# A change to a kernel

A Trainium2 kernel in raw Bass. Each change is traced through the code before it is run; then its result is given, and at the end why.

## The inputs

From the reference program:

~~~python
D_MODEL = 1024
BATCH = 1
SEQ = 256
DEPTH = 2
RMS_EPS = 1e-6
Q_BLOCK = 128
NEG_INF = -1e30
T5_BUCKETS = 32
T5_MAX_EXACT = T5_BUCKETS // 2
T5_MAX_DISTANCE = 1024
DIFF_HEADS = 4
DIFF_HEAD_DIM = 64
DIFF_QK_WIDTH = DIFF_HEADS * 2 * DIFF_HEAD_DIM
DIFF_V_WIDTH = DIFF_HEADS * 2 * DIFF_HEAD_DIM
MOBA_HEADS = 4
MOBA_HEAD_DIM = 128
MOBA_BLOCK = 256
MOBA_TOPK = 3
MOBA_Q_CHUNK = 32
MOBA_WIDTH = MOBA_HEADS * MOBA_HEAD_DIM
MLA_HEADS = 8
MLA_Q_RANK = 256
MLA_KV_RANK = 128
MLA_NOPE_DIM = 64
MLA_ROPE_DIM = 32
MLA_V_DIM = 64
MLA_WIDTH = MLA_HEADS * MLA_V_DIM
ROPE_THETA = 10000.0
N_BRANCH = 3
BRANCH_WIDTH = 512
N_BIAS_HEADS = DIFF_HEADS + MOBA_HEADS
D_FF = 4 * D_MODEL
IN_SPLITS = (DIFF_QK_WIDTH, DIFF_QK_WIDTH, DIFF_V_WIDTH,
             MOBA_WIDTH, MOBA_WIDTH, MOBA_WIDTH,
             MLA_Q_RANK, MLA_KV_RANK, MLA_ROPE_DIM,
             N_BRANCH * D_MODEL)
IN_OFFSETS = tuple(sum(IN_SPLITS[:i + 1]) for i in range(len(IN_SPLITS) - 1))
def setup_inputs(seed=0):
    out = dict(first_inputs(seed))
    for name, value in second_inputs(seed + 1).items():
        if name != "x":
            out[name + "_2"] = value
    return out
def setup_inputs(seed=0):
    import zlib
    import numpy as np
    out = dict(_drawn_inputs(seed))
    spreads = {}
    factors = {'mla_q_norm': 6.193,
     'mla_kv_norm': 3.008,
     'dn_a_log_2': 5.673,
     'dn_norm_2': 64.0,
     'rk_w2_2': 8.0,
     'rk_a0_2': 4.594,
     'rk_k_k_2': 24.247,
     'rk_k_a_2': 9.051,
     'rk_ln_w_2': 64.0,
     'rk_ln_b_2': 64.0,
     'hy_conv_b_2': 8.0,
     'hy_ffn_b1_2': 7.375,
     'hy_ffn_b2_2': 5.408,
     'hy_ffn_b3_2': 5.146,
     'hy_ffn_freq_2': 8.0,
     'hy_deltas_2': 5.603,
     'ple_norm_2': 4.477,
     'ln_g_2': 4.058,
     'ln_b_2': 3.922}
    for name, (base, spread) in spreads.items():
        noise = np.random.default_rng([zlib.crc32(name.encode()), seed]).standard_normal(out[name].shape)
        drawn = base * np.exp(spread * noise) if base else spread * noise
        out[name] = jnp.asarray(drawn.astype(out[name].dtype))
    for name, factor in factors.items():
        out[name] = (out[name] * factor).astype(out[name].dtype)
    return out
~~~

## The kernel

This version passes the check below. Parts that the changes do not touch are left out, as marked.

~~~python
import math
import numpy as np
import concourse.bass as bass
from concourse import mybir
from concourse.alu_op_type import AluOpType as ALU
FP32 = mybir.dt.float32
FP32R = mybir.dt.float32r
INT32 = mybir.dt.int32
ACT = mybir.ActivationFunctionType
AX = mybir.AxisListType
P = 128
S = 256
# ... lines 13 to 50 left out
SLOTS = 4
AHEAD = 2
PIECE = 2048
LINES = 256
# ... lines 55 to 109 left out
    out["reverse"] = (p + c == P - 1)
    out["minus_t"] = tiles(-np.linspace(0.0, 1.0, S, dtype=f32)[:, None])
    out["not_first"] = np.where(p == 0, NEG, 0.0)
    tl = np.linspace(0.0, 1.0, S, dtype=f32)[:, None]
    fb = np.linspace(1e-4, 15, 16, dtype=f32)[None, :]
    an = (f32(2.0 * math.pi / S) * np.arange(S, dtype=f32)[:, None] * fb).astype(f32)
    feats = np.zeros((P, S))
    feats[:HY_EMB] = np.concatenate([tl, np.cos(an), -np.sin(an)], -1).T
    out["feats"] = feats
    stage = lambda name: ("all" if name in ("ident", "ones", "pairs", "head_sel") else
                          "first" if name in ("flip", "causal", "bucket", "inv_freq", "lam") else
                          "even" if name[:4] in ("same", "unit", "sele", "side", "rk_m", "stri", "leve") else "odd")
    return {which: {name: np.ascontiguousarray(v, dtype=f32) for name, v in out.items() if stage(name) == which}
            for which in ("all", "first", "even", "odd")}
def offsets(sets):
    out, most, start = {}, 0, 0
    for which, tables in sets.items():
        at = start
        for name, a in tables.items():
            out[name] = (at, a.shape[1])
            at += a.shape[1]
        if which == "all":
            start = at
        most = max(most, at + (N_BIAS * SCORE_W + 8 if which == "first" else 0))
    return out, most
def split(ap, *dims):
    if len(dims) == 1:
        return ap
    names = "abcde"[:len(dims)]
    return ap.rearrange(f"p ({' '.join(names)}) -> p {' '.join(names)}", **dict(zip(names, dims)))
class Signal:
    def __init__(self, counts, nc, name, step=1):
        self.counts, self.name, self.sem, self.step, self.n = counts, name, nc.alloc_semaphore(name), step, 0
        counts.signals[name] = self
    def __call__(self, *event):
        self.n += self.step
        self.same(*event)
        return self.sem, self.step
    def same(self, *event):
        if event:
            assert event not in self.counts.made, event
            self.counts.made[event] = (self.name, self.n)
class Engine(Signal):
    def __init__(self, counts, nc, name, engine):
        super().__init__(counts, nc, name)
        self.engine, self.passed = engine, {}
    def wait_ge(self, *events):
        for event in events:
            name, value = (self.name, self.n) if event is self else self.counts.value(event)
            if value > self.passed.get(name, 0):
                self.passed[name] = value
                self.engine.wait_ge(self.counts.signals[name].sem, value)
class Counts:
    def __init__(self, first=None):
        self.first, self.made, self.signals, self.banks = first, {}, {}, {}
    def value(self, event):
        if event in self.made:
            return self.made[event]
        return self.first.made[event] if self.first else ("", 0)
    def bank(self, use):
        return self.first.banks[use] if self.first else 0
class Kernel:
    def __init__(self, nc, dram, table_at, table_words, counts):
        self.nc, self.dram, self.table_at, self.counts = nc, dram, table_at, counts
        self.T = Engine(counts, nc, "tensor_done", nc.tensor)
        self.V = Engine(counts, nc, "vector_done", nc.vector)
        self.A = Engine(counts, nc, "scalar_done", nc.scalar)
        self.G = Engine(counts, nc, "gpsimd_done", nc.gpsimd)
        self.SP = Engine(counts, nc, "sync_done", nc.sync)
        self.slot_loaded = [Signal(counts, nc, f"slot{j}_loaded", 16) for j in range(SLOTS)]
        self.x_loaded, self.skew_loaded, self.cols_loaded, self.small_loaded, self.rows_loaded, self.scratch_stored, self.out_stored = [
            Signal(counts, nc, name, 16) for name in ("x_loaded", "skew_loaded", "cols_loaded", "small_loaded", "rows_loaded",
                                                      "scratch_stored", "out_stored")]
        self.tables_loaded, self.pre_loaded, self.post_loaded = [
            Signal(counts, nc, name, 16) for name in ("tables_loaded", "pre_loaded", "post_loaded")]
        words = (nc.sbuf_usable_end - nc.sbuf_base) // 4 - 64
        self.words = words
        nc.alloc_sbuf_tensor("memory", [P, words], FP32)
        self.origin = nc.sbuf_base - 4 * words
        assert self.origin % 32 == 0
        self.top = self.places = 0
# ... lines 191 to 197 stand in the diff
        self.pieces, self.piece, self.held = [], {}, {}
        self.cut_high = self.cut_low = self.loaded = 0
    def take(self, *dims):
        n = int(np.prod(dims))
        at = -(-self.top // 8) * 8
        self.top = at + n
        assert self.top <= self.words, (self.top, self.words)
        return split(self.words_at(at, n), *dims)
    def words_at(self, at, n, dtype=FP32, name=None):
        self.places += 1
        return self.nc.alloc_sbuf_tensor_at(name or f"place{self.places}", [P, n], dtype, offset=self.origin + 4 * at)[:]
    def start_at(self, past):
        self.top += (past - self.origin - 4 * self.top) % LINES // 4
    def take_parts(self, name, *dims, past=LINES // 4):
        n = int(np.prod(dims))
        parts = []
        for part in ("high", "low"):
            self.start_at(past)
            self.top += n
            assert self.top <= self.words
            parts.append(split(self.words_at(self.top - n, n, FP32R, f"{name}_{part}"), *dims))
        return tuple(parts)
    def table(self, name):
        at, n = self.table_at[name]
        return self.tables[:, at:at + n]
    def inclusive(self, d):
        return self.table(f"rk_mask{d}")[:, P:2 * P]
    def strict(self, d):
        return self.table(f"rk_mask{d}")[:, 2 * P:3 * P]
    def claim(self, *use, bank=None, warm=0):
        if bank is None:
            bank = self.turn % self.ring
            self.turn += 1
        if self.bank_use[bank] is not None:
            self.T.wait_ge(("free", *self.bank_use[bank]))
        self.bank_use[bank] = use
        self.counts.banks[use] = bank
        for _ in range(warm):
            self.nc.tensor.matmul(self.banks[bank][:, 0:P], self.table("ident"), self.table("ident"), start=True, stop=True)
        return self.banks[bank]
    def bank(self, *use):
        return self.banks[self.counts.bank(use)]
    def plan(self, name, dims, src):
        self.piece[name] = len(self.pieces)
        self.pieces.append((dims, src))
    def hold(self, name, *events):
        self.held[self.piece[name]] = events
    def blank(self):
        self.pieces.append(None)
    def columns(self, name, w, first, n=S):
        self.plan(name, (KT, n), w[:, :, first:first + n])
    def rows(self, name, w, tile, tiles, first, n):
        self.plan(name, (tiles, n), w[:, tile:tile + tiles, first:first + n])
    def by_rows(self, name, w, first, n=WB):
        for half in range(2):
            self.rows((*name, half), w, half * KT // 2, KT // 2, first, n)
    def size(self, p):
        return int(np.prod(self.pieces[p][0]))
    def halves(self, p):
        n = self.size(p)
        half = n // 2 // 128 * 128
        return ((0, half), (half, n)) if half else ((0, n),)
    def load_piece(self):
        p, nc, SP = self.loaded, self.nc, self.SP
        self.loaded += 1
        if self.pieces[p] is None:
            return
        dims, src = self.pieces[p]
        before = [q for q in range(p % SLOTS, p, SLOTS) if self.pieces[q] is not None]
        if before:
            SP.wait_ge(("used", before[-1]))
        SP.wait_ge(*self.held.get(p, ()))
        slot = p % SLOTS
        nc.sync.dma_start(split(self.raw[slot][:, 0:self.size(p)], *dims), src).then_inc(*self.slot_loaded[slot]("loaded", p))
    def load_up_to(self, name):
        while self.loaded <= self.piece[name]:
            self.load_piece()
    def load_beyond(self, name):
        last = min(self.piece[name] + 1 + SLOTS, len(self.pieces))
        while self.loaded < last:
            self.load_piece()
    def high_of_next(self):
# ... lines 280 to 285 left out
        high = self.cut[p % SLOTS][0]
        A.wait_ge(("loaded", p))
        for j, (lo, hi) in enumerate(self.halves(p)):
            nc.scalar.activation(high[:, lo:hi], self.raw[p % SLOTS][:, lo:hi], ACT.Copy).then_inc(*A("high", p, j))
    def low_of_next(self):
# ... lines 291 to 296 left out
        high, low = self.cut[p % SLOTS]
        for j, (lo, hi) in enumerate(self.halves(p)):
            V.wait_ge(("high", p, j))
            nc.vector.tensor_tensor(low[:, lo:hi], self.raw[p % SLOTS][:, lo:hi], high[:, lo:hi].bitcast(FP32),
# ... lines 301 to 308 left out
    def weights(self, name, *dims):
# ... lines 310 to 312 left out
        return p, [split(part[:, 0:n], *dims) for part in self.cut[p % SLOTS]]
# ... lines 314 to 318 left out
    def pair(self, use, piece, xT, ready, kt=KT, bank=None, warm=0):
        T = self.T
        b = self.claim(*use, bank=bank, warm=warm)
        p, w = self.weights(piece, kt, S)
# ... lines 323 to 329 left out
    def token_major(self, use, pieces, xT, n, ready):
# ... lines 331 to 333 left out
        for name, m in pieces:
            p, w = self.weights(name, m, n)
# ... lines 336 to 349 left out
    def token_tile(self, use, pieces, t, xT, n, ready, last):
        T = self.T
        for half in range(len(pieces)):
            parts = pieces[half]
            b, k0, kt = self.claim(*use, half, t), 0, sum(m for _, m in parts)
            for name, m in parts:
                p, w = self.weights(name, m, n)
# ... lines 357 to 443 left out
class FirstPlaces:
    def __init__(self, k, x):
# ... lines 446 to 455 left out
        self.hT = k.take_parts("hT", KT, S)
# ... lines 457 to 470 left out
        self.branchT = k.take_parts("branchT", 3 * 4, S)
# ... lines 472 to 477 left out
        self.lowT = k.take_parts("lowT", 3, S)
# ... lines 479 to 585 left out
def by_tiles_tensor(k, f, name, ready, between=None):
    T = k.T
    for t in range(TT):
        b = k.claim(*name, t, warm=6 if between and t == 0 else 0)
        for j, (part, m) in enumerate(k.halves_of(name)):
            if between and (t, j) == (0, 1):
                between()
            p, w = k.weights(part, m, WB)
# ... lines 594 to 649 left out
def queries_tensor(k, f, l):
    T = k.T
    p, uq = k.weights(("uq", l), 2, 768)
# ... lines 653 to 667 left out
def keys_tensor(k, f, l):
    nc, T = k.nc, k.T
    p, ukv = k.weights(("ukv", l), 2 * WB)
# ... lines 671 to 693 left out
def gate_tensor(k, f, l, n):
    T = k.T
    b = k.claim("gate", l, n, bank=6 + n % 2)
    p, w = k.weights(("gate", l, n), KT, S)
# ... lines 698 to 706 left out
def branch_tensor(k, f, l, g, half):
    T = k.T
    p, w = k.weights(("branch", l, g, half), 4, WB)
# ... lines 710 to 799 left out
def mlp_tensor(k, f, l):
    nc, T = k.nc, k.T
    acc = [k.claim("mlp", l, t, half, bank=2 * t + half) for t in range(TT) for half in range(2)]
    for i in range(TURNS):
# ... lines 804 to 806 left out
        for t, j in [(t, j) for t in range(TT) for j in range(2)] if end else [(None, j) for j in range(2)]:
            p, w = k.weights(("down", l, i, j), 2, D)
# ... lines 809 to 883 left out
        at, cut = t * D + half * WB, slice(half * WB, (half + 1) * WB)
# ... lines 885 to 902 left out
        at, cut = t * D + half * WB, slice(half * WB, (half + 1) * WB)
# ... lines 904 to 1206 left out
        cut, n = slice(half * WB, (half + 1) * WB), 48 + 2 * t + half
# ... lines 1208 to 1411 left out
class ClosePlaces:
    def __init__(self, k, i, x, mixed, hT, free_at):
# ... lines 1414 to 1420 left out
        self.pT = k.take_parts(f"pT{i}", TT, S)
# ... lines 1422 to 1454 left out
def close_tensor(k, i, c, meanwhile=None):
# ... lines 1456 to 1461 left out
    for half in range(2):
        banks = {t: k.claim("ple_gate", i, half, t) for t in CLOSE_ORDER[i]}
        for j, (name, m) in enumerate(k.halves_of(("ple_gate", i, half))):
            p, w = k.weights(name, m, WB)
# ... lines 1466 to 1482 left out
    cut = slice(half * WB, (half + 1) * WB)
# ... lines 1484 to 1501 left out
        cut = slice(half * WB, (half + 1) * WB)
# ... lines 1503 to 1551 left out
        cut = slice(half * WB, (half + 1) * WB)
# ... lines 1553 to 1589 left out
        cut = slice(half * WB, (half + 1) * WB)
# ... lines 1591 to 1601 left out
        cut = slice(half * WB, (half + 1) * WB)
# ... lines 1603 to 1620 left out
class EvenPlaces:
    def __init__(self, k, x):
# ... lines 1623 to 1625 left out
        k.start_at(LINES // 4)
        m_at = k.top
        self.hT = k.take_parts("hT_even", KT, S)
# ... lines 1629 to 1669 left out
        k.top = k.slots_at + 2 * 2 * PIECE
# ... lines 1671 to 1673 left out
        assert k.top == k.slots_at + SLOTS * 2 * PIECE
# ... lines 1675 to 1729 left out
def silu_tensor(k, e, which):
    T = k.T
    banks = [k.claim("silu", which, t, bank=6 + t) for t in range(TT)]
    for half in range(2):
        p, w = k.weights(("silu", which, half), KT // 2, WB)
# ... lines 1735 to 1742 left out
def shifted_tensor(k, e):
    T = k.T
    for n in range(7):
        b = k.claim("shifted", n, bank=6 + n % 2)
        p, w = k.weights(("shifted", n), KT, S)
# ... lines 1748 to 1885 left out
        cut = slice(c * P, (c + 1) * P)
# ... lines 1887 to 1917 left out
        cut, tag = slice(c * P, (c + 1) * P), ("dn", d, step)
# ... lines 1919 to 2020 left out
    cut, tag = slice(c * P, (c + 1) * P), ("rk", d, step)
# ... lines 2022 to 2037 left out
    d, step, cut, tag, M, values = sums_of_unit(k, e, n)
# ... lines 2039 to 2049 left out
    d, step, cut, tag, M, values = sums_of_unit(k, e, n)
# ... lines 2051 to 2059 left out
    d, step, cut, tag, M, values = sums_of_unit(k, e, n)
# ... lines 2061 to 2068 left out
    d, step, cut, tag, M, values = sums_of_unit(k, e, n)
# ... lines 2070 to 2085 left out
    cut, tag = slice(c * P, (c + 1) * P), ("rk", d, step)
# ... lines 2087 to 2154 left out
        cut = slice(t * P, (t + 1) * P)
# ... lines 2156 to 2700 left out
        cut = slice(h * P, (h + 1) * P)
# ... lines 2702 to 2708 left out
        cut = slice(h * P, (h + 1) * P)
# ... lines 2710 to 2933 left out
class OddPlaces:
    def __init__(self, k, x, even_close):
# ... lines 2936 to 2938 left out
        self.hT = k.take_parts("hT_odd", KT, S)
# ... lines 2940 to 2959 left out
        assert k.top <= k.slots_at + 2 * 2 * PIECE
# ... lines 2961 to 3056 left out
def odd_w_out_tensor(k, o, banks, j):
    T, ready, m = k.T, k.turned("mixedT", 1), KT // 2
    for half, t in ((0, 0), (1, 0), (0, 1), (1, 1)) if j else ((0, 0), (0, 1), (1, 0), (1, 1)):
        p, w = k.weights(("w_out_2", 1, half, j), m, WB)
# ... lines 3061 to 3260 left out
    nc, V, mag, cut = k.nc, k.V, o.mag[n][hf], HALVES[hf]
# ... lines 3262 to 3277 left out
    nc, V, cut = k.nc, k.V, HALVES[hf]
# ... lines 3279 to 3300 left out
    nc, V, cut = k.nc, k.V, HALVES[hf]
# ... lines 3302 to 3453 left out
        cut = slice(half * WB, (half + 1) * WB)
# ... lines 3455 to 3515 left out
~~~

## The check

Each version is built for the chip and then run in the instruction-level simulator with its race detector on. The run must end, and the outputs must be finite and agree with the reference within bounds. A version can fail by a data race, a semaphore race, a deadlock, NaN or inf, wrong values, a read of memory that it has not written, or a refusal by the build. The simulator fills memory that was never written with NaN and refuses most reads of bytes that still belong to an earlier tile.

## Change 1, to the kernel above

~~~diff
--- before.py
+++ after.py
@@ -191,7 +191,7 @@
         self.banks = [nc.alloc_psum_tensor(f"bank{j}", [P, 512], FP32)[:] for j in range(8)]
         self.bank_use, self.turn, self.ring = [None] * 8, 0, 8
         self.slots_at = self.top
-        self.cut = [self.take_parts(f"weights{j}", PIECE, past=LINES // 2) for j in range(SLOTS)]
+        self.cut = [self.take_parts(f"weights{j}", PIECE, past=LINES // 4) for j in range(SLOTS)]
         self.raw = [self.words_at(self.top - ((SLOTS - 1 - j) * 2 + 1) * PIECE, PIECE) for j in range(SLOTS)]
         self.tables_at = self.top
         self.tables = self.take(table_words)
~~~

### Trace

1. There is one hunk with one changed line. `take_parts(f"weights{j}", PIECE, past=LINES // 4)` replaces `past=LINES // 2` for the four weight slots. It touches the start addresses of `weights0..3_high` and `_low`, of `raw[j]` (computed from `self.top`), of `tables_at` and `tables`, and of what is taken behind them from that `top`. No semaphore, PSUM bank, shape or issue order is edited.

2. What does the new value do? `start_at` adds `(past - self.origin - 4 * self.top) % LINES // 4` words. The start residue modulo 256 bytes was 128 and becomes 64. The first call happens at top = 0, since `self.top = self.places = 0` is set just before and the bank lines do not move top. The leading pad d is therefore (128 - origin) % 256 / 4 words before, and (64 - origin) % 256 / 4 after.

3. Do the parts stay contiguous? n = 2048 words = 8192 bytes = 32 × 256, so after the first pad every further `start_at` adds 0. Slot j lies at d + 4096j: high at d + 4096j, low at d + 4096j + 2048. Top ends at d + 16384.

4. Does `raw` still coincide with low? `raw[0]` starts at top - 7·2048 = d + 2048, which is low of slot 0. `raw[1]` starts at top - 5·2048 = d + 6144, and `raw[3]` at top - 2048 = d + 14336. All match low. The in-place subtraction in `low_of_next` keeps the same element-for-element alias, and its wait `V.wait_ge(("high", p, j))` is unchanged.

5. Is the new start legal for the operands? Residue 64 is a multiple of 4, the FP32 element size. The Trainium skill's SBUF page asks only for start at a multiple of the element size, so legality closes. The partition ranges do not change.

6. Does anything name the slots without going through `cut`? `self.slots_at = self.top` executes before the pad, so `slots_at` = 0 both before and after. `EvenPlaces` sets `k.top = k.slots_at + 2 * 2 * PIECE` = 8192 and asserts after its takes that top is `k.slots_at + SLOTS * 2 * PIECE` = 16384. `OddPlaces` asserts `k.top <= k.slots_at + 2 * 2 * PIECE`. None of these sees d, so the asserts cannot catch a moved slot.

7. What does d mean for those places? Slot 1 occupies [d + 4096, d + 8192). The even places occupy the window [8192, 16384), meant as slots 2 and 3. With d = 0 they abut exactly. With d > 0 the last d words of slot 1's low and raw lie inside the first d words of the even window. For the odd places, below 8192, slot 2 starts at d + 8192, so a positive d cannot make them meet slots 2 and 3.

8. Is slot 1 written to its end? Pieces such as `("silu", which, half)` with KT // 2 by WB, 4 × 512, are 2048 words, and KT × S = 8 × 256 is 2048 too. The DMA of `load_piece` fills `raw[1]` wholly, and `low_of_next` rewrites the tail. Its waits cover only `("used", before[-1])` and `held`; neither is tied to even places by address. `blank()` exists to skip a slot.

9. Which d held before? The origin is only asserted to be a multiple of 32. If origin % 256 is 128, d was 0 and becomes (64 - 128) % 256 / 4 = 48 words, an overlap of 192 bytes per partition. If the residue is 0, d goes from 32 to 16 and any overlap shrinks. The printed `slots_at` arithmetic with exact equality at 16384 fits a former d of 0, for which the separate value `LINES // 2` would serve; a former positive d would already have overlapped full slot 1 pieces. The value of `sbuf_base` and the takes in the even window are left out, so this stays an inference.

10. Does space run out? `tables` moves with top: by 48 words in the first case, by -16 in the second. Later `start_at` calls round to residue 64, so the shift is absorbed or grows to 64 words (256 bytes). The total cannot be formed.

11. If d is 48, what shows first? The SP queue loads the tail of `raw[1]` by DMA while an engine uses the first 192 bytes of the even window. No printed wait joins the two. That is an unordered pair of accesses; changed values would be its consequence.

12. Weighing: aliasing, alignment and the asserts close. The open risk is the unpadded `slots_at` against padded slots, most likely opened by this residue. A data race between slot 1's tail and the even places ranks first, a space refusal second; a pass remains possible if the origin leaves d smaller.

Verdict before the run: it fails with a data race (chance of passing: 36 in 100).

### Result

The version read memory that it had not written, or went out of bounds.

~~~text
RuntimeError: Attempt to read data for sbuf tensor weights1_low_52 (id: 10) accessed memory that's potentially conflicting with
  - place98_148 (line 208, 
~~~

## Trying a fix

Steps 6 and 7 found this: `weights1_low` ends d words past `slots_at + 2 * 2 * PIECE`. `place98`, an unnamed place, is likely the first of the even window; the message is cut after line 208. `slots_at` has to be taken after the pad, which moves every user.

~~~diff
--- before.py
+++ after.py
@@ -191,4 +191,5 @@
         self.banks = [nc.alloc_psum_tensor(f"bank{j}", [P, 512], FP32)[:] for j in range(8)]
         self.bank_use, self.turn, self.ring = [None] * 8, 0, 8
+        self.start_at(LINES // 4)
         self.slots_at = self.top
         self.cut = [self.take_parts(f"weights{j}", PIECE, past=LINES // 4) for j in range(SLOTS)]
~~~

With the pad first, `slots_at` is d and the first `start_at` of the slots adds 0, so slot 1 ends exactly at `slots_at + 2 * 2 * PIECE`. The slots and tables stay where the change put them. The risk is a left-out take in the lent windows that pads to another residue and breaks the equality assert. The unnamed `place98` suggests plain takes, which round to 8 words, and d is a multiple of 8. Chance of passing: 85 in 100.

The patched version passed the check.

The pass confirms the overlap and shows that d was positive, since a zero pad would have left the program as it was; its value stays unprinted, and the patched version was not run on a chip. The patch cures the fault and adds no order. The change's residue is kept, while the places addressed from `slots_at` move by d words. The forecast's plain takes in the window were a guess at left-out lines.

## Why change 1 failed

The rule that decides is the check's: it "refuses most reads of bytes that still belong to an earlier tile". Here the read through `weights1_low` met bytes of `place98`, so the refusal needs no unordered pair. Sharing bytes alone is not refused: `raw[j]` shares them with the low part in the kernel that passes.

The old `past=LINES // 2` most likely protected these lines by giving d = 0, that is, origin % 256 = 128. The residue is inferred; it is not printed.

The addresses really coincide, so by the code a chip would overwrite weights, or an even place (not run).

The trace in hindsight. Steps 6 and 7 found the real overlap. Step 11 went wrong. It took the pair to be the DMA into `raw[1]` against an engine's use of the window, and went from "No printed wait joins the two" to an unordered pair. It never followed the reads of the low part, the matmul operands that `weights` returns from `self.cut`, under the name `weights{j}_low`. Step 12 should have ranked the refusal of such a read above a data race.

The two cases of step 9 hold, but `assert self.origin % 32 == 0` allows eight residues; residue 96, for instance, gives d of 8 before and 56 after. Its inference of a former d of 0 still fits the results. The second risk in step 12, a space refusal, did not appear, and the patched version builds.

To carry over. When a change alters an alignment pad, check whether a base recorded before the pad is later used to address what lies behind it. Where a read under one name can then meet bytes that still belong to another, weigh the checker's refusal of the read before a race.
